# A change to a kernel

A Trainium2 kernel in raw Bass. Each change is traced through the code before it is run; then its result is given, and at the end why.

## The inputs

From the reference program:

~~~python
D_MODEL = 1024
BATCH = 1
SEQ = 512
DEPTH = 2
GRID_W = 64
CTX_LEN = 256
N_MIXERS = 2
RMS_EPS = 1e-6
RW_HEAD = 64
RW_WIDTH = D_MODEL
RW_HEADS = RW_WIDTH // RW_HEAD
W_LORA = 64
A_LORA = 64
RW_IN_COLS = 4 * RW_WIDTH + 2 * (W_LORA + A_LORA)
RW_MIX_COLS = 3 * RW_WIDTH + 2 * (W_LORA + A_LORA)
GN_EPS = 64e-5
DA_HEADS = 8
DA_HEAD = 64
DA_VHEAD = 2 * DA_HEAD
DA_QW = DA_HEADS * 2 * DA_HEAD
DA_VW = DA_HEADS * DA_VHEAD
DA_GW = DA_VW
DA_IN_COLS = 2 * DA_QW + DA_VW + DA_GW
SUBLN_EPS = 1e-5
ROPE_THETA = 10000.0
ROPE_FREQS = DA_HEAD // 4
Q_BLOCK = 128
N_A = (DEPTH + 1) // 2
N_B = DEPTH // 2
EPS = 1e-6
N_MOD = 9
GROUP_W = 256
MIX_W = 4 * GROUP_W
FNET_HEADS = 4
FNET_HD = GROUP_W // FNET_HEADS
MLA_HEADS = 4
QK_NOPE = 64
QK_ROPE = 32
AXIS_ROPE = QK_ROPE // 2
V_HD = 64
Q_RANK = 192
KV_RANK = 128
ROPE_BASE = 10000.0
SGU_HEADS = 4
SGU_HD = GROUP_W // SGU_HEADS
SGU_CHUNK = 128
POOL_WINDOWS = (2, 4, 8, 16)
POOL_GROUPS = len(POOL_WINDOWS)
D_FF = 2816
OFF_F = 0
def setup_inputs(seed=0):
    out = dict(first_inputs(seed))
    for name, value in second_inputs(seed + 1).items():
        if name != "x":
            out[name + "_2"] = value
    return out
def setup_inputs(seed=0):
    import zlib
    import numpy as np
    out = dict(_drawn_inputs(seed))
    spreads = {}
    factors = {'norm_g': 6.042,
     'rw_w2': 44.588,
     'rw_a0': 7.036,
     'rw_a2': 7.198,
     'rw_gn_g': 64.0,
     'rw_gn_b': 64.0,
     'da_qn': 42.377,
     'da_kn': 49.826,
     'da_lam': 8.0,
     'da_subln': 177.336,
     'ctx_2': 64.0,
     'c_ctx_2': 20.191,
     'g_ffn1_2': 21.368,
     'g_q_2': 200.0,
     'w_uq_2': 10.314,
     'g_kv_2': 200.0,
     'g_sgu_2': 29.208,
     'b_sgu_2': 200.0,
     's_pool_2': 22.52,
     'g_ffn2_2': 22.216,
     'rw_kk': 6.877,
     'b_ada_2': 8.0,
     'w13_ffn1_2': 4.157,
     'w2_ffn1_2': 4.194,
     'g_mix_2': 6.58,
     'w_in_2': 2.972,
     'w_fnet_2': 23.799,
     'w_ukv_2': 3.398,
     'w_sgu_2': 8.0,
     'w_pool_2': 8.0,
     'w_out_2': 2.939,
     'w13_ffn2_2': 4.161,
     'w2_ffn2_2': 4.17}
    for name, (base, spread) in spreads.items():
        noise = np.random.default_rng([zlib.crc32(name.encode()), seed]).standard_normal(out[name].shape)
        drawn = base * np.exp(spread * noise) if base else spread * noise
        out[name] = jnp.asarray(drawn.astype(out[name].dtype))
    for name, factor in factors.items():
        out[name] = (out[name] * factor).astype(out[name].dtype)
    return out
~~~

## The kernel

This version passes the check below. Parts that the changes do not touch are left out, as marked.

~~~python
import math
from contextlib import ExitStack
import concourse.bass as bass
import numpy as np
from concourse import mybir
from concourse.alu_op_type import AluOpType as ALU
F32 = mybir.dt.float32
ACT = mybir.ActivationFunctionType
AX = mybir.AxisListType.X
P = 128
D = 1024
KT = D // P
# ... lines 13 to 15 left out
NB = T // P
# ... lines 17 to 42 left out
    up, lo = same & (col > row), same & (row > col)
    def level(n):
        two = row // (2 * n) == col // (2 * n)
        low = two & (row % (2 * n) >= n) & (col % (2 * n) < n)
        return low, low.T
    low1, up1 = level(1)
    t["neg_level1"] = f(-np.concatenate([up1, low1, up1], 1).astype(np.float32))
    t["levels"] = f(np.concatenate([m for n in INV_LEVELS for m in level(n)], 1))
    t["strict"] = f(np.concatenate([up, lo], 1))
    incl = np.concatenate([same & (col >= row), same & (row >= col)], 1).astype(np.float32)
    t["incl"] = f(incl)
    t["neg_incl"] = f(-incl)
    def rotation(n, half):
        m = np.zeros((P, P), np.float32)
        for p in range(n):
            if p % (2 * half) < half:
                m[p + half, p] = -1.0
            else:
                m[p - half, p] = 1.0
        return m
    t["rot_da"] = rotation(P, 16)
    rot = rotation(96, 8)
    rot[:HD, :] = 0
    rot[:, :HD] = 0
    t["rot_mla"] = rot
    eps = np.zeros((P, 8), np.float32)
    eps[:] = [1e-6, 1e-5, 64e-5, 1e-12, 0, 0, 0, 0]
    t["eps"] = eps
    t["chunk_reset"] = np.broadcast_to(f((np.arange(T) % CH != 0)[None]), (P, T)).copy()
    return t
def phase_tables():
    t = {}
    n = np.arange(LAT)
    rowid, colid = (n // 64).astype(np.float32), (n % 64).astype(np.float32)
    def rope(dim_half, theta_inv, parts):
        cos, sin = np.ones((P, LAT), np.float32), np.zeros((P, LAT), np.float32)
        for p in parts:
            d = p % (4 * dim_half)
            ids = rowid if d // (2 * dim_half) == 0 else colid
            ang = ids * theta_inv[d % dim_half]
            cos[p], sin[p] = np.cos(ang), np.sin(ang)
        return np.concatenate([cos, sin], 1)
    inv = (np.float32(10000.0) ** (-np.arange(16, dtype=np.float32) / np.float32(16))).astype(np.float32)
    t["rope_da"] = rope(16, inv, range(P))
    inv2 = (np.float32(10000.0) ** (-np.arange(0, 16, 2, dtype=np.float32) / np.float32(16))).astype(np.float32)
    t["rope_mla"] = rope(8, inv2, range(64, 96))
    c = np.arange(HD)
    ang = 2 * np.pi * ((c[:, None] * c[None]) % HD) / HD
    z = np.zeros((HD, HD))
    cs = [np.block([[m, z], [z, m]]) for m in (np.cos(ang), np.sin(ang))]
    t["dft_head"] = np.concatenate(cs, 1).astype(np.float32)
    for name, L in (("dft_lat", LAT), ("dft_ctx", CTX)):
        i = np.arange(L)
        a = 2 * np.pi * ((i[:, None] * i[None]) % L) / L
        s = 1.0 / math.sqrt(L * HD)
        both = np.stack([np.cos(a) * s, -np.sin(a) * s], 0).reshape(2, L // P, P, L)
        t[name] = both.transpose(2, 0, 1, 3).reshape(P, -1).astype(np.float32)
    inv_count = np.zeros((P, 2, T), np.float32)
    for g, w in enumerate((2, 4, 8, 16)):
        for c0, L in BOTH:
            i = np.arange(L)
            lo_, hi_ = np.clip(i - w // 2, 0, L), np.clip(i - w // 2 + w, 0, L)
            inv_count[HD * (g % 2):HD * (g % 2) + HD, g // 2, c0:c0 + L] = 1.0 / (hi_ - lo_)
    t["inv_count"] = inv_count.reshape(P, 2 * T)
    return t
def offsets(tables):
    out, at = {}, 0
    for k, v in tables.items():
        out[k] = (at, v.shape[1])
        at += v.shape[1]
    return out, at
PARAMS = (
    [("silu_in", 32)]
    + [("norm_g", 16), ("lora_mu", 2), ("da_qn", 1), ("da_kn", 1), ("da_subln", 1)]
    + [("ada_b", 48), ("pair", PAIRS * 12)]
    + [("b_ada_2", 144), ("g_ffn1", 16), ("g_mix", 16), ("g_ffn2", 16), ("g_final", 8)]
    + [("g_q", 4), ("g_kv", 2), ("g_sgu", 4), ("s_pool", 4)]
)
PARAM_AT, N_PARAM = {}, 0
for _n, _w in PARAMS:
    PARAM_AT[_n] = (N_PARAM, _w)
    N_PARAM += _w
(MU_R, MU_K, MU_V, W0_F, W0_B, A0_F, A0_B, KKW, KAW, RKW, GNG, GNB) = range(12)
# ... lines 126 to 132 stand in the diff
    def __init__(self, eng, own, i=0):
        self.eng, self.own, self.i, self.count = eng, own, i, {}
    def mark(self, ins, sig=None):
        sig = sig or self.own
        ins.then_inc(sig.h, 1)
        self.count[sig] = self.count.get(sig, 0) + 1
        return sig
    def __call__(self, ins, sig=None):
        sig = self.mark(ins, sig)
        self.eng.wait_ge(sig.h, sig.at(self.i, self.count[sig]))
    def end(self):
        for sig, n in self.count.items():
            assert n == sig.per, f"{sig.name}: {n} a turn, stated {sig.per}"
class Kernel:
    def __init__(self, nc, stack, dram):
        self.nc, self.stack, self.dram = nc, stack, dram
        self.signals = {}
        sb = lambda name, n: stack.enter_context(nc.sbuf_tensor(name, [P, n], F32))
        self.const_at, n_const = offsets(constant_tables())
        self.phase_at, _ = offsets(phase_tables())
        self.consts = sb("consts", n_const)
        self.params = sb("params", N_PARAM)
        self.X = sb("x_res", KT * T)
        self.HN = sb("x_normed", KT * T)
        self.ring = sb("weight_ring", 2 * FT * 256)
        self.mods = sb("mods", 192 * 2)
        self.small = sb("small", 512)
        self.arena_n = 24448
        self.arena = sb("arena", self.arena_n)
        self.PS = stack.enter_context(nc.psum_tensor("banks", [P, 8 * PSUM_BANK], F32))
    def sig(self, name, per=1):
        if name not in self.signals:
            self.signals[name] = Signal(self.nc, self.stack, name)
        s = self.signals[name]
        s.per = per
        return s
    def advance(self, turns, *sigs):
        for s in sigs:
            s.base += s.per * turns
    def const(self, name):
        at, n = self.const_at[name]
        return self.consts[:, at:at + n]
    def par(self, name):
        at, n = PARAM_AT[name]
        return self.params[:, at:at + n]
    def x3(self, t):
        return t[:, :].rearrange("p (k n) -> p k n", n=T)
    def carve(self, region, sizes):
        out, at = [], 0
        for n in sizes:
            out.append(region[:, at:at + n])
            at += n
        assert at <= region.shape[1], (at, region.shape)
        return out
    def load_constants(self):
        nc = self.nc
        loaded = self.sig("constants_loaded", 64)
        zeroed = self.sig("zeroed")
        X3 = self.x3(self.X)
        with nc.Block() as block:
            @block.sync
            def _(sp):
                sp.dma_start(self.consts[:, :], self.dram["consts"]).then_inc(loaded.h, 16)
                sp.dma_start(self.params[:, :], self.dram["params"]).then_inc(loaded.h, 16)
                sp.dma_start(X3[:, :, 0:LAT], self.dram["x_t"]).then_inc(loaded.h, 16)
                sp.dma_start(X3[:, :, LAT:T], self.dram["ctx_t"]).then_inc(loaded.h, 16)
                sp.wait_ge(loaded.h, loaded.at(0, 64))
        self.advance(1, loaded)
    def conditioning(self, name, n_tiles, silu_at, bias, out):
        nc, PS = self.nc, self.PS
        turns = n_tiles // 8
        w = [self.sig(f"ada_w_ready{s}", 16) for s in range(2)]
        mm = [self.sig(f"ada_row_done{s}") for s in range(2)]
        rowc = [self.sig(f"ada_row_copied{s}") for s in range(2)]
        tr = [self.sig(f"ada_transposed{s}") for s in range(2)]
        ev = [self.sig(f"ada_tile_out{s}") for s in range(2)]
        silu_ready = self.sig("silu_ready")
        W = [self.ring[:, s * 5632:s * 5632 + 4096].rearrange("p (k n) -> p k n", n=512) for s in range(2)]
        sil = self.small[:, 0:16]
        rows = self.arena[0:2, 0:1024].rearrange("p (s n) -> p s n", n=512)
        ident = self.const("ident")
        src = self.dram[name]
        with nc.Block() as block:
            @block.sync
            def _(sp):
                with sp.Fori(0, turns) as i:
                    for s in range(2):
                        sp.wait_ge(mm[s].h, mm[s].at(i, 0))
                        sp.dma_start(W[s], src[bass.ds(2 * i + s, 1)].rearrange("a p k n -> p (a k) n")).then_inc(w[s].h, 16)
            @block.scalar
            def _(act):
                nc.scalar.activation(sil, self.par("silu_in")[:, silu_at:silu_at + 16], ACT.Silu).then_inc(silu_ready.h, 1)
                with act.Fori(0, turns) as i:
                    for s in range(2):
                        act.wait_ge(mm[s].h, mm[s].at(i, 1))
                        act.wait_ge(tr[s].h, tr[s].at(i, 0))
                        nc.scalar.copy(rows[:, s, :], PS[0:2, s * 512:s * 512 + 512]).then_inc(rowc[s].h, 1)
            @block.tensor
            def _(pe):
                pe.wait_ge(silu_ready.h, silu_ready.at(0, 1))
                with pe.Fori(0, turns) as i:
                    for s in range(2):
                        pe.wait_ge(w[s].h, w[s].at(i, 16))
                        pe.wait_ge(rowc[s].h, rowc[s].at(i, 0))
                        for k in range(KT):
                            ins = nc.tensor.matmul(PS[0:2, s * 512:s * 512 + 512], sil[:, 2 * k:2 * k + 2], W[s][:, k, :],
                                                   start=k == 0, stop=k == KT - 1)
                        ins.then_inc(mm[s].h, 1)
                    for s in range(2):
                        pe.wait_ge(rowc[s].h, rowc[s].at(i, 1))
                        pe.wait_ge(ev[s].h, ev[s].at(i, 0))
                        for j in range(4):
                            o = (2 + s) * 512 + 2 * j
                            ins = nc.tensor.matmul(PS[:, o:o + 2], rows[:, s, j * P:j * P + P], ident[0:2, 0:2], start=True, stop=True)
                        ins.then_inc(tr[s].h, 1)
            @block.vector
            def _(dve):
                with dve.Fori(0, turns) as i:
                    for s in range(2):
                        dve.wait_ge(tr[s].h, tr[s].at(i, 1))
                        o = (2 + s) * 512
                        nc.vector.tensor_tensor(
                            out[:, bass.ds(8 * i + 4 * s, 4), :],
                            PS[:, o:o + 8].rearrange("p (j c) -> p j c", c=2),
                            bias[:, bass.ds(8 * i + 4 * s, 4)].unsqueeze(2).broadcast_to([P, 4, 2]),
                            ALU.add).then_inc(ev[s].h, 1)
        self.advance(turns, *w, *mm, *rowc, *tr, *ev)
        self.advance(1, silu_ready)
    def norm(self, segs, gain, shift, scale, out, eps_col=0):
        nc, PS = self.nc, self.PS
        X, C = self.x3(self.X), segs[-1][0] + segs[-1][1]
        sq_ready, acc_ready = self.sig("squares_ready"), self.sig("squares_added")
        sum_done, std_ready = self.sig("norm_sum_done"), self.sig("norm_std_ready")
        hat_ready, gain_ready, own = self.sig("normed_ready"), self.sig("norm_gain_ready"), self.sig("dve_order")
        out_ready = self.sig("norm_out_ready")
        acc, rstd, s0, s1, A = self.carve(self.arena, [T, T, T, T, 16])
        sq = [s0, s1]
        A = A.rearrange("p (k c) -> p k c", c=2)
        ones, eps = self.const("ones"), self.const("eps")[:, eps_col:eps_col + 1]
        with nc.Block() as block:
            @block.scalar
            def _(act):
                for k in range(1, KT):
                    if k > 2:
                        act.wait_ge(acc_ready.h, acc_ready.at(0, k - 2))
# ... lines 278 to 315 left out
    def linear(self, name, n_groups, kt, x, segs, kind, out=None, gate=None, index=None):
# ... lines 317 to 335 left out
        with nc.Block() as block:
            @block.sync
            def _(sp):
                def load(i, s):
                    sp.wait_ge(mm[s].h, mm[s].at(i, 0))
                    g = src[index, bass.ds(2 * i + s, 1)] if index is not None else src[bass.ds(2 * i + s, 1)]
                    sp.dma_start(W[s], g.rearrange("a p k n -> p (a k) n")).then_inc(w[s].h, 16)
                run(sp, load)
# ... lines 344 to 402 left out
    def half_gate(self, gate):
        nc, done = self.nc, self.sig("half_gate_ready")
# ... lines 405 to 411 left out
    def final(self, src):
        nc, stored = self.nc, self.sig("stored", 16)
        with nc.Block() as block:
            @block.sync
            def _(sp):
                sp.dma_start(self.dram["out"], src).then_inc(stored.h, 16)
                sp.wait_ge(stored.h, stored.at(0, 16))
        self.advance(1, stored)
# ... lines 420 to 428 left out
    def lora_inputs(self):
# ... lines 430 to 435 left out
        own, shifted, tanh_ready = self.sig("dve_order"), self.sig("lora_shifted"), self.sig("lora_tanh_ready")
# ... lines 437 to 452 left out
    def rwkv(self):
# ... lines 454 to 490 left out
        sig = self.sig
        w_ready, pads = sig("pair_w_ready", 32), sig("pads_zeroed")
        proj_done, u_copied, gate_ready = sig("proj_done", 4), sig("u_copied", 3), sig("gate_silu_ready")
        cur_ready, lora_done, rates_ready = sig("pair_params_ready"), sig("lora_done", 4), sig("rates_ready", 4)
        ksq_ready, kss_done, knorm_ready = sig("k_square_ready"), sig("k_sum_done"), sig("k_norm_ready")
        bsq_ready, bsum_done = sig("bonus_ready"), sig("bonus_sum_done")
        L_ready, exp_ready, streams = sig("log_decay_ready", 2), sig("exps_ready", 8), sig("streams_ready", 2)
        a_done, m_done, a_copied = sig("a_products_done", NB), sig("m_products_done", NB), sig("a_copied", NB)
        aoff_ready, xt_ready, m_ready = sig("a_levels_ready", 5 * NB), sig("inverse_updated", 6 * NB), sig("m_masked", NB)
        z_done, z_copied, xz_done = sig("z_done", 5 * NB), sig("z_copied", 5 * NB), sig("xz_done", 5 * NB)
        hats_ready, tr_done, tm_ready = sig("hats_ready", NB), sig("transposed", NB), sig("time_major_ready", NB)
        g_done, g_ready, y_done, y_ready = sig("g_done", NB), sig("g_ready", NB), sig("y_done", NB), sig("y_ready", NB)
        out_done, o_copied, block_ready = sig("block_products_done", NB), sig("o_copied", NB), sig("block_ready", NB)
        scan_done, state_ready = sig("scan_done", 22), sig("state_ready", 22)
        oscan_done, o_ready, osum_done = sig("o_scan_done"), sig("o_ready"), sig("o_sum_done")
        osq_ready, ovar_done, ostd_ready = sig("o_square_ready"), sig("o_var_done"), sig("o_std_ready")
        pair_done = sig("pair_done")
        own = sig("dve_order", 136)
        mm, tt = nc.tensor.matmul, nc.vector.tensor_tensor
        pairs = [(s, d) for s in range(1, NCH) for d in range(2)]
        with nc.Block() as block:
            @block.sync
            def _(sp):
                with sp.Fori(0, PAIRS) as i:
                    sp.wait_ge(proj_done.h, proj_done.at(i, 0))
                    sp.dma_start(Wp, self.dram["rw_pair"][bass.ds(i, 1)].rearrange("a p k n -> p (a k) n")).then_inc(w_ready.h, 16)
                    sp.wait_ge(lora_done.h, lora_done.at(i, 0))
                    sp.dma_start(W2, self.dram["rw_lora2"][bass.ds(i, 1)].rearrange("a p n -> p (a n)")).then_inc(w_ready.h, 16)
            @block.gpsimd
            def _(pool):
                with pool.Fori(0, PAIRS) as i:
                    pool.wait_ge(pair_done.h, pair_done.at(i, 0))
# ... lines 523 to 526 left out
                    for b in range(NB):
                        pool.wait_ge(a_copied.h, a_copied.at(i, b + 1))
                        for l in range(5):
                            if b:
                                pool.wait_ge(z_done.h, z_done.at(i, 5 * b))
# ... lines 532 to 534 left out
            def _(pe):
                with pe.Fori(0, PAIRS) as i:
                    pe.wait_ge(pair_done.h, pair_done.at(i, 0))
                    pe.wait_ge(w_ready.h, w_ready.at(i, 32))
                    for j in range(4):
# ... lines 540 to 543 left out
                        ins.then_inc(proj_done.h, 1)
                    pe.wait_ge(u_copied.h, u_copied.at(i, 3))
                    pe.wait_ge(gate_ready.h, gate_ready.at(i, 1))
                    for q in range(4):
# ... lines 548 to 551 left out
                        ins.then_inc(lora_done.h, 1)
# ... lines 553 to 557 left out
                    pe.wait_ge(rates_ready.h, rates_ready.at(i, 4))
# ... lines 559 to 562 left out
                    for b in range(NB):
                        sl = slice(b * P, b * P + P)
                        if b:
                            pe.wait_ge(block_ready.h, block_ready.at(i, b))
                            pe.wait_ge(o_copied.h, o_copied.at(i, b))
# ... lines 568 to 580 left out
                        pe.wait_ge(hats_ready.h, hats_ready.at(i, b + 1))
# ... lines 582 to 592 left out
                        for l in range(5):
# ... lines 594 to 597 left out
                            ins.then_inc(z_done.h, 1)
                            pe.wait_ge(z_copied.h, z_copied.at(i, 5 * b + l + 1))
# ... lines 600 to 603 left out
                            ins.then_inc(xz_done.h, 1)
# ... lines 605 to 607 left out
                        ins.then_inc(g_done.h, 1)
                        pe.wait_ge(g_ready.h, g_ready.at(i, b + 1))
# ... lines 610 to 613 left out
                        ins.then_inc(y_done.h, 1)
                        pe.wait_ge(y_ready.h, y_ready.at(i, b + 1))
# ... lines 616 to 631 left out
                    pe.wait_ge(block_ready.h, block_ready.at(i, NB))
                    pe.wait_ge(o_copied.h, o_copied.at(i, NB))
                    for n, (s, d) in enumerate(pairs):
                        if n >= 2:
                            pe.wait_ge(state_ready.h, state_ready.at(i, n - 1))
                        mm(bank(d)[:, 0:P], Mst[:, ORDER[d][s], d], Nall[:, ORDER[d][s - 1], d], start=True, stop=True).then_inc(scan_done.h, 1)
                    pe.wait_ge(state_ready.h, state_ready.at(i, 22))
# ... lines 639 to 645 left out
                    pe.wait_ge(o_ready.h, o_ready.at(i, 1))
# ... lines 647 to 650 left out
            def _(act):
                with act.Fori(0, PAIRS) as i:
                    act.wait_ge(pads.h, pads.at(i, 1))
                    for j in range(3):
                        act.wait_ge(proj_done.h, proj_done.at(i, j + 1))
                        nc.scalar.copy(U[:, j, 1:1 + LAT], PS[:, j * 1024:j * 1024 + LAT])
                        nc.scalar.copy(U[:, j, LAT + 3:T + 3], PS[:, j * 1024 + LAT:j * 1024 + T]).then_inc(u_copied.h, 1)
                    act.wait_ge(proj_done.h, proj_done.at(i, 4))
                    nc.scalar.activation(Gs, PS[:, 3072:3072 + T], ACT.Silu).then_inc(gate_ready.h, 1)
                    act.wait_ge(cur_ready.h, cur_ready.at(i, 1))
                    for q in range(4):
                        act.wait_ge(lora_done.h, lora_done.at(i, q + 1))
                        dst = (sw if q < 2 else aD)[:, q % 2]
                        nc.scalar.activation(dst, PS[:, q * 1024:q * 1024 + T], ACT.Sigmoid, bias=cur[:, W0_F + q:W0_F + q + 1]).then_inc(rates_ready.h, 1)
# ... lines 665 to 674 left out
                    for b in range(NB):
# ... lines 676 to 678 left out
                        nc.scalar.copy(As, bk(0)[:, :, 2:4]).then_inc(a_copied.h, 1)
# ... lines 680 to 684 left out
                        for l in range(5):
                            act.wait_ge(z_done.h, z_done.at(i, 5 * b + l + 1))
                            if l:
                                act.wait_ge(xz_done.h, xz_done.at(i, 5 * b + l))
                            nc.scalar.copy(Z, bank(0).rearrange("p (h d n) -> p h d n", h=2, n=P)).then_inc(z_copied.h, 1)
                        act.wait_ge(g_done.h, g_done.at(i, b + 1))
                        nc.scalar.copy(GK[:, :, 0], bank(3)[:, 0:256].rearrange("p (d h n) -> p d h n", d=2, n=HD)).then_inc(g_ready.h, 1)
                        act.wait_ge(y_done.h, y_done.at(i, b + 1))
                        nc.scalar.copy(YY.rearrange("p d w h n -> p (d w h n)"), bank(4)).then_inc(y_ready.h, 1)
                        act.wait_ge(out_done.h, out_done.at(i, b + 1))
                        nc.scalar.copy(oT[:, b * P:b * P + P], bank(5)[:, 0:P]).then_inc(o_copied.h, 1)
# ... lines 696 to 698 left out
            def _(dve):
                with dve.Fori(0, PAIRS) as i:
# ... lines 701 to 704 left out
                    for j, (dst, m) in enumerate(((r, MU_R), (k, MU_K), (v, MU_V))):
                        dve.wait_ge(u_copied.h, u_copied.at(i, j + 1))
# ... lines 707 to 709 left out
                    for d in range(2):
                        dve.wait_ge(rates_ready.h, rates_ready.at(i, 3 + d))
# ... lines 712 to 744 left out
                    for b in range(NB):
# ... lines 746 to 749 left out
                        for w, src in enumerate((kb, bb)):
                            s_ = src[:, :, sl].rearrange("p d (c n) -> p d c n", c=2)
                            L(tt(hats[:, w], s_, ep, ALU.mult), hats_ready if w else None)
                        dve.wait_ge(a_copied.h, a_copied.at(i, b + 1))
# ... lines 754 to 761 left out
                        for l in range(5):
                            dve.wait_ge(xz_done.h, xz_done.at(i, 5 * b + l + 1))
# ... lines 764 to 775 left out
                        for c in range(2):
                            for d in range(2):
                                ins = nc.vector.scalar_tensor_tensor(Mst[:, 2 * b + c, d], ident, EPc[:, d, 2 * b + c:2 * b + c + 1],
                                                                     Mtmp[:, c, d], ALU.mult, ALU.add)
                                L(ins, block_ready if (c, d) == (1, 1) else None)
                    for n, (s, d) in enumerate(pairs):
                        dve.wait_ge(scan_done.h, scan_done.at(i, n + 1))
                        N_ = Nall[:, ORDER[d][s], d]
                        L(tt(N_, N_, bank(d)[:, 0:P], ALU.add), state_ready)
                    dve.wait_ge(o_copied.h, o_copied.at(i, NB))
                    dve.wait_ge(oscan_done.h, oscan_done.at(i, 1))
                    L(tt(oT, oT, bank(2, T), ALU.add), o_ready)
# ... lines 788 to 795 left out
                    L(tt(Y[:, bass.ds(i, 1), :].rearrange("p a n -> p (a n)"), oT, Gs, ALU.mult), pair_done)
                    self.own_turns = L.count[own]
                    L.end()
        self.advance(PAIRS, w_ready, pads, proj_done, u_copied, gate_ready, cur_ready, lora_done, rates_ready, ksq_ready,
                     kss_done, knorm_ready, bsq_ready, bsum_done, L_ready, exp_ready, streams, a_done, m_done, a_copied,
                     aoff_ready, xt_ready, m_ready, z_done, z_copied, xz_done, hats_ready, tr_done, tm_ready, g_done,
                     g_ready, y_done, y_ready, out_done, o_copied, block_ready, scan_done, state_ready, oscan_done,
                     o_ready, osum_done, osq_ready, ovar_done, ostd_ready, pair_done, own)
    def diff_attention(self):
# ... lines 805 to 825 left out
        sig = self.sig
        lam_loaded, lam_sums, lam_exps, lam_row, lam_bc = sig("lam_loaded", 32), sig("lam_sums"), sig("lam_exps"), sig("lam_row"), sig("lam_broadcast")
        lam_ready = sig("lam_ready")
        own = sig("dve_order")
        at, n = self.phase_at["rope_da"]
        with nc.Block() as block:
            @block.sync
            def _(sp):
                sp.dma_start(lamv, self.dram["da_lam"]).then_inc(lam_loaded.h, 16)
                sp.dma_start(rope, self.dram["tables"][:, at:at + n]).then_inc(lam_loaded.h, 16)
                sp.wait_ge(lam_loaded.h, lam_loaded.at(0, 32))
            @block.vector
            def _(dve):
                L = Chain(dve, own)
                dve.wait_ge(lam_loaded.h, lam_loaded.at(0, 32))
# ... lines 841 to 843 left out
                L(nc.vector.reduce_sum(lrow[:, 0:2], prod, axis=AX), lam_sums)
                dve.wait_ge(lam_exps.h, lam_exps.at(0, 1))
                L(tt(lrow[:, 4:5], lrow[:, 2:3], lrow[:, 3:4], ALU.subtract))
                L(nc.vector.tensor_scalar(lrow[:, 5:6], lrow[:, 4:5], lam_init, -1.0, ALU.add, ALU.mult), lam_row)
                dve.wait_ge(lam_bc.h, lam_bc.at(0, 1))
                L(nc.vector.tensor_copy(neg_lam, bank(0, 1)))
                L.mark(nc.vector.tensor_scalar_mul(subln, self.par("da_subln"), 1.0 - lam_init), lam_ready)
                self.advance(L.count[own], own)
            @block.scalar
            def _(act):
                act.wait_ge(lam_sums.h, lam_sums.at(0, 1))
                nc.scalar.activation(lrow[:, 2:4], lrow[:, 0:2], ACT.Exp).then_inc(lam_exps.h, 1)
            @block.tensor
            def _(pe):
                pe.wait_ge(lam_row.h, lam_row.at(0, 1))
                mm(bank(0, 1), ones[0:1, :], lrow[:, 5:6], start=True, stop=True).then_inc(lam_bc.h, 1)
        self.advance(1, lam_loaded, lam_sums, lam_exps, lam_row, lam_bc, lam_ready)
        QT = LAT // P
        w_ready, proj, qk_copied, v_copied, gate = sig("da_w_ready", 16), sig("da_proj_done", 4), sig("qk_copied", 2), sig("v_copied"), sig("da_gate_ready")
        sq_ready, sum_done, std_ready, qkn = sig("qk_squares_ready", 2), sig("qk_sums_done", 2), sig("qk_std_ready", 2), sig("qk_normed", 2)
        rot_done, roped = sig("qk_rotated", 2), sig("qk_roped", 2)
        vt_done, vt_ready = sig("v_transposed"), sig("v_time_major_ready")
        s_done, max_ready, p_ready, attn_ready = sig("scores_done", 2 * QT), sig("max_ready", 2 * QT), sig("probs_ready", 2 * QT), sig("attn_ready", QT)
        pt_done, at_ready = sig("attn_transposed", QT), sig("attn_t_ready", QT)
        pv_done, osq, osum, ostd, head_done = sig("pv_done"), sig("out_square_ready"), sig("out_sum_done"), sig("out_std_ready"), sig("head_done")
        own = sig("dve_order", 28)
        with nc.Block() as block:
            @block.sync
            def _(sp):
                with sp.Fori(0, 8) as i:
                    sp.wait_ge(proj.h, proj.at(i, 0))
                    sp.dma_start(W, self.dram["da_head"][bass.ds(i, 1)].rearrange("a p k n -> p (a k) n")).then_inc(w_ready.h, 16)
            @block.tensor
            def _(pe):
                with pe.Fori(0, 8) as i:
                    pe.wait_ge(head_done.h, head_done.at(i, 0))
# ... lines 880 to 891 left out
                    pe.wait_ge(v_copied.h, v_copied.at(i, 1))
# ... lines 893 to 910 left out
                    for q in range(QT):
                        if q + 1 < QT:
                            scores(q + 1)
                        pe.wait_ge(attn_ready.h, attn_ready.at(i, q + 1))
# ... lines 915 to 923 left out
                    ins.then_inc(pv_done.h, 1)
# ... lines 925 to 927 left out
            def _(act):
                with act.Fori(0, 8) as i:
                    act.wait_ge(proj.h, proj.at(i, 1))
                    nc.scalar.copy(QK[:, 0, 0:LAT], bank(0)).then_inc(qk_copied.h, 1)
                    act.wait_ge(proj.h, proj.at(i, 2))
                    nc.scalar.copy(QK[:, 1], bank(2, T)).then_inc(qk_copied.h, 1)
                    act.wait_ge(proj.h, proj.at(i, 3))
                    nc.scalar.copy(V, bank(4, T)).then_inc(v_copied.h, 1)
# ... lines 936 to 945 left out
                    for q in range(QT):
                        for c in range(2):
                            act.wait_ge(max_ready.h, max_ready.at(i, 2 * q + c + 1))
# ... lines 949 to 953 left out
                    act.wait_ge(pv_done.h, pv_done.at(i, 1))
# ... lines 955 to 958 left out
            def _(dve):
                with dve.Fori(0, 8) as i:
                    L = Chain(dve, own, i)
                    for j, n in enumerate((LAT, T)):
                        dve.wait_ge(qk_copied.h, qk_copied.at(i, j + 1))
# ... lines 964 to 973 left out
                    def maxima(q):
                        for c in range(2):
                            dve.wait_ge(s_done.h, s_done.at(i, 2 * q + c + 1))
                            L(nc.vector.reduce_max(stat[:, q, 4 + c:5 + c], bank(2 * c, T), axis=AX))
                            L(nc.vector.tensor_scalar_mul(stat[:, q, c:c + 1], stat[:, q, 4 + c:5 + c], -scale), max_ready)
                    maxima(0)
                    for q in range(QT):
# ... lines 981 to 988 left out
                        L(stt(attn[:, q % 2], Pf[:, q % 2, 0], stat[:, q, 6:7], Pf[:, q % 2, 1], ALU.mult, ALU.add), attn_ready)
# ... lines 990 to 992 left out
                    L(stt(Y[:, bass.ds(i, 1), :].rearrange("p a n -> p (a n)"), O, subln, G, ALU.mult, ALU.mult), head_done)
                    L.end()
        self.advance(8, w_ready, proj, qk_copied, v_copied, gate, sq_ready, sum_done, std_ready, qkn, rot_done, roped, vt_done,
                     vt_ready, s_done, max_ready, p_ready, attn_ready, pt_done, at_ready, pv_done, osq, osum, ostd, head_done, own)
    def load_context(self):
        nc, X3, loaded = self.nc, self.x3(self.X), self.sig("context_loaded", 16)
        with nc.Block() as block:
            @block.sync
            def _(sp):
                sp.dma_start(X3[:, :, LAT:T], self.dram["ctx2_t"]).then_inc(loaded.h, 16)
                sp.wait_ge(loaded.h, loaded.at(0, 16))
        self.advance(1, loaded)
    def mixers(self, layer, last):
# ... lines 1006 to 1012 left out
        loaded = self.sig("mix_tables_loaded", 96)
        with nc.Block() as block:
            @block.sync
            def _(sp):
                for name, dst in zip(names, tabs):
                    at, n = self.phase_at[name]
                    sp.dma_start(dst, self.dram["tables"][:, at:at + n]).then_inc(loaded.h, 16)
                sp.dma_start(mixw, self.dram["mix_w"][layer]).then_inc(loaded.h, 16)
                sp.wait_ge(loaded.h, loaded.at(0, 96))
# ... lines 1022 to 1027 left out
    def local_mixers(self, layer, last, MO, Z, R, tabs, fn, sgu, pool, bsg):
# ... lines 1029 to 1046 left out
        sig, mm, tt = self.sig, nc.tensor.matmul, nc.vector.tensor_tensor
        pooled, pool_done, pool_order = sig("pooled"), sig("pool_products_done"), sig("pool_order")
        zc_done, zc_copied = sig("head_dft_done"), sig("head_dft_copied")
        f_done, f_copied, fw_done, fw_out = sig("fourier_done"), sig("fourier_copied"), sig("fourier_mixed"), sig("fourier_out")
        gelu, vsq, vsum, vstd, vn = sig("gelu_ready"), sig("v_square_ready"), sig("v_sum_done"), sig("v_std_ready"), sig("v_normed")
        vt_done, vt_ready, sg_done, sg_out = sig("v_blocks_transposed"), sig("v_blocks_ready"), sig("gates_done"), sig("gates_out")
        pw_done, own = sig("pool_mixed"), sig("dve_order")
        with nc.Block() as block:
            @block.gpsimd
            def _(gp):
                L = Chain(gp, pool_order)
# ... lines 1058 to 1076 left out
                L.mark(nc.gpsimd.tensor_copy(PA[:, 0:1], PA[:, 1:2]), pooled)
                self.advance(L.count[pool_order], pool_order)
            @block.tensor
            def _(pe):
# ... lines 1081 to 1119 left out
                pe.wait_ge(pooled.h, pooled.at(0, 1))
# ... lines 1121 to 1174 left out
        self.advance(1, pooled)
    def latent_attention(self, layer, last, MO, Z, R, rope, uq, ukv):
# ... lines 1177 to 1192 left out
        sig, mm, tt, stt = self.sig, nc.tensor.matmul, nc.vector.tensor_tensor, nc.vector.scalar_tensor_tensor
        sq, sums, std, normed = sig("low_rank_squares"), sig("low_rank_sums"), sig("low_rank_std"), sig("low_rank_normed")
        kr_rot, kr_ready = sig("rope_key_rotated"), sig("rope_key_ready")
        q_done, q_copied, q_rot, q_ready = sig("q_heads_done"), sig("q_heads_copied"), sig("q_heads_rotated"), sig("q_heads_ready")
        k_done, k_copied, v_done, v_copied2 = sig("k_heads_done"), sig("k_heads_copied"), sig("v_blocks_done"), sig("v_blocks_copied")
        s_done, mx, p_ready, pn = sig("mla_scores_done"), sig("mla_max_ready"), sig("mla_probs_ready"), sig("mla_probs_normed")
        pt_done, at_ready, pv_done, o_out = sig("mla_probs_transposed"), sig("mla_probs_t_ready"), sig("mla_pv_done"), sig("mla_out")
        own = sig("dve_order")
        units = [(h, qt) for h in range(4) for qt in range(C // P)]
        key_tiles = lambda qt: list(range(NB)) if qt < LAT // P else list(range(LAT // P, NB))
        with nc.Block() as block:
            @block.tensor
            def _(pe):
# ... lines 1206 to 1258 left out
                def values(u):
                    h, qt = units[u]
                    hs = slice(HD * (h % 2), HD * (h % 2) + HD)
                    pe.wait_ge(at_ready.h, at_ready.at(0, u + 1))
                    if u >= 2:
                        pe.wait_ge(o_out.h, o_out.at(0, u - 1))
                    kts = key_tiles(qt)
                    for t in kts:
                        ins = mm(PS[hs, (6 + u % 2) * 512:(6 + u % 2) * 512 + P], Vt[:, t, HD * h:HD * h + HD], AT[:, u % 2, t * P:t * P + P],
                                 start=t == kts[0], stop=t == kts[-1])
                    ins.then_inc(pv_done.h, 1)
                scores(0)
                for u in range(len(units)):
# ... lines 1272 to 1274 left out
                    if u:
                        values(u - 1)
                values(len(units) - 1)
            @block.scalar
            def _(act):
# ... lines 1280 to 1302 left out
                for u in range(len(units)):
# ... lines 1304 to 1307 left out
                    if u >= 2:
                        act.wait_ge(pv_done.h, pv_done.at(0, u - 1))
                    nc.scalar.copy(AT[:, u % 2, ks], bank(4, T)[:, ks]).then_inc(at_ready.h, 1)
            @block.vector
            def _(dve):
# ... lines 1313 to 1345 left out
                def out(u):
                    h, qt = units[u]
                    hs = slice(HD * (h % 2), HD * (h % 2) + HD)
                    dve.wait_ge(pv_done.h, pv_done.at(0, u + 1))
# ... lines 1350 to 1364 left out
        self.advance(len(units), s_done, mx, p_ready, pn, pt_done, at_ready, pv_done, o_out)
def build(nc, dram, upto="all"):
    with ExitStack() as stack:
        K = Kernel(nc, stack, dram)
# ... lines 1369 to 1425 left out
def packed(i):
# ... lines 1427 to 1429 left out
    out["consts"] = cat(list(constant_tables().values()), 1)
# ... lines 1431 to 1439 left out
    lora2 = np.stack([a["rw_w2"][0].reshape(P, C), a["rw_a2"][0].reshape(P, C)], 0)
# ... lines 1441 to 1445 left out
    for n in (1, 2):
        w13 = a[f"w13_ffn{n}_2"].reshape(DEPTH, KT, P, 2, FT, P)
        out[f"w13_{n}"] = np.ascontiguousarray(w13.transpose(0, 4, 2, 1, 3, 5)).reshape(DEPTH, FT, P, KT, 2 * P)
        out[f"w2_{n}"] = np.stack([group_columns(w, FT, 256) for w in a[f"w2_ffn{n}_2"]])
# ... lines 1450 to 1452 left out
    out["w_in"] = np.stack([group_columns(w, KT, 256) for w in w_in])
    out["w_out"] = np.stack([group_columns(w, KT, 256) for w in a["w_out_2"]])
# ... lines 1455 to 1468 left out
    out["tables"] = cat(list(phase_tables().values()), 1)
    s1 = np.stack([columns(a["c"]), columns(a["c_ctx"])], 2).reshape(P, 16)
    s2 = np.stack([columns(a["c_2"]), columns(a["c_ctx_2"])], 2).reshape(P, 16)
# ... lines 1472 to 1476 left out
    cols = {
        "silu_in": cat([s1, s2], 1), "norm_g": columns(a["norm_g"]), "lora_mu": columns(mu[3 * C:]),
        "da_qn": twice(a["da_qn"][0]), "da_kn": twice(a["da_kn"][0]), "da_subln": columns(a["da_subln"]),
        "ada_b": columns(a["ada_b"]), "pair": np.stack([columns(v) for v in per_pair], 2).reshape(P, -1),
# ... lines 1481 to 1500 left out
~~~

## The check

Each version is built for the chip and then run in the instruction-level simulator with its race detector on. The run must end, and the outputs must be finite and agree with the reference within bounds. A version can fail by a data race, a semaphore race, a deadlock, NaN or inf, wrong values, a read of memory that it has not written, or a refusal by the build. The simulator fills memory that was never written with NaN and refuses most reads of bytes that still belong to an earlier tile.

## Change 1, to the kernel above

~~~diff
--- before.py
+++ after.py
@@ -126,7 +126,8 @@
 class Signal:
     def __init__(self, nc, stack, name):
         self.h = stack.enter_context(nc.semaphore(name))
-        self.name, self.base, self.per = name, 0, 1
+        self.name, self.base, self.per = name, 1, 1
+        nc.sync.sem_inc(self.h, 1)
     def at(self, i, k):
         return self.per * i + (self.base + k)
 class Chain:
~~~

### Trace

1. One hunk, in `Signal.__init__`. `self.base` starts at 1 instead of 0, and `nc.sync.sem_inc(self.h, 1)` is emitted on the sync queue when the signal is created. It touches every semaphore made through `Kernel.sig`. No buffer, PSUM bank, shape or index changes.

2. Arithmetic. `at` returns `self.per * i + (self.base + k)`, and `advance` does `s.base += s.per * turns`. `loaded` has per 64, so `loaded.at(0, 64)` is 65; one sync step plus four DMAs of 16 give 65. For `silu_ready`, `at(0, 1)` is 2: one from sync, one from the activation. `mm[s].at(0, 0)` is 1 and `at(turns-1, 1)` is turns+1, both reached. Since `sig` constructs a `Signal` only when `name not in self.signals`, a reused name such as `dve_order` gets no second step. Totals agree, and `Chain.end` compares only `sig.per`, which is untouched.

3. Can a shifted wait hang? The printed `sig(...)` calls stand before their `with nc.Block()`, so each sync step precedes sync's own body in that block. In `conditioning`, sync waits `mm[s].at(i, 0)`, 1 on the first trip, after its own step. PE waits `rowc[s].at(0, 0)` = 1 and `ev[s].at(0, 0)` = 1, and ACT waits `tr[s].at(0, 0)` = 1; sync supplies all of them without waiting on those engines. Nothing deadlocks.

4. Can a wait pass before its data is ready? Sync adds exactly 1. A value of at least 1+k therefore needs at least k producer increments, whether or not the sync step has landed. Data ordering survives, so wrong values and data races do not follow from the arithmetic.

5. DMA semaphores: `loaded`, `w[s]` and others hold 1 at their first DMA. The Trainium skill's page on DMA says a DMA semaphore must be 0 at first use and is waited on in multiples of 16. Here the waits become 65 and 17. The count still demands every engine's share: 17 is 1+16, so a partial DMA cannot meet it. Whether the builder or simulator enforces the convention is not printed; it remains a risk of refusal.

6. Is the sync step ordered with the other engines' increments? The end of `load_constants` shows that a block boundary orders earlier work: only sync waits on `loaded`, yet ACT reads `self.par("silu_in")` in the next block without such a wait. The new step, however, is emitted between two blocks, after the closing boundary of the earlier one. No printed line makes ACT, PE or DVE wait for sync between that step and the body. The Trainium skill's architecture page says the engines have their own instruction streams and synchronize only through semaphores.

7. In `conditioning` the exposure is small. `mm[s]` is incremented after PE waits for `w[s]`, whose DMA sync issues after its steps, so sync comes first. `rowc`, `tr` and `ev` follow that chain. `silu_ready` at 2 needs both increments in either order, so only one set meets it.

8. `norm` differs. Its printed signals are `squares_ready`, `squares_added` and more, and its opening is a scalar body, `for k in range(1, KT)`, with `if k > 2: act.wait_ge(acc_ready.h, acc_ready.at(0, k - 2))`. Trips k=1 and k=2 start with no wait; k=3 waits for `acc_ready` at 2. The lines that increment `sq_ready` are left out. If each trip marks it once, as two `sq` buffers suggest, ACT can add 2 before the sync step lands. A consumer's wait for `sq_ready.at(0, 1)` = 2 can then be met by sync plus the first square, or by both squares, unless left-out lines already order the consumer after the sync step.

9. The same form appears in printed lines at `pads`: ACT waits `pads.at(i, 1)`, 2 on the first trip, but there Pool adds once per trip, each time after its wait for `pair_done`, and that makes both steps necessary. `proj_done` also closes, because `w_ready` comes from sync. The exposed cases are blocks where sync has no body, a producer runs two steps ahead and nothing orders the consumer after the sync step, as may be so in `norm`. There a wait has alternative increments: harmless to the data by step 4, but an unordered increment to a race detector.

10. Weighing: counts, data ordering and progress all hold. What remains is one foreign increment per semaphore that no printed line orders with the producers of a block lacking a sync body. An entry barrier in `Block` would close it, but none is shown. The DMA start value of 1 is second. The forecast is a semaphore race, with a pass quite possible if block entry joins the engines.

Verdict before the run: it fails with a semaphore race (chance of passing: 40 in 100).

### Result

The version failed with a semaphore race.

~~~text
SemaphoreRace: Activation (I-5964) waits for semaphore $213 head_dft_done >= 2, which can be met by PE (I-5851) (incremented it to 1), PE (I-5853) (incremented it to 2) and also by PE (I-5851) (incremented it to 1), PE (I-5853) (incremented it to 2), PE (I-5855) (incremented it to 3), PE (I-5857) (incremented it to 4), PE (I-5859) (incremented it to 6): on hardware the wait may pass after either.
~~~

## Trying a fix

Step 8 found this: `head_dft_done` >= 2, awaited by Activation I-5964, is met by PE I-5851 and I-5853 without sync's step; the jump from 4 to 6 likely holds it. Every engine must wait for that step at creation, which covers all signals.

~~~diff
--- before.py
+++ after.py
@@ -129,4 +129,6 @@
         self.name, self.base, self.per = name, 1, 1
         nc.sync.sem_inc(self.h, 1)
+        for eng in (nc.sync, nc.tensor, nc.vector, nc.scalar, nc.gpsimd):
+            eng.wait_ge(self.h, 1)
     def at(self, i, k):
         return self.per * i + (self.base + k)
~~~

Each engine now waits for the count 1 before it can add to the semaphore, so sync's step precedes every producer, and a wait for 2 always means sync plus the first product. The new waits count only that step, and all later increments are ordered after it. Sync steps before it waits, so no deadlock follows. The remaining risks are a `sig` call inside an open block in left-out lines and waits emitted between blocks; both seem small. Chance of passing: 87 in 100.

The patched version passed the check.

The run confirms that making the engines wait for sync's step closes the race at every signal the check meets; the patched version was not run on a chip. It cures the ordering and keeps the change, with more order than needed: "Every engine must wait" is too strong, since the engines that increment a signal are enough. It gives up the engines' freedom to run ahead of sync when a signal is created.

## Why change 1 failed

An increment that a wait did not count is safe when it is ordered after the wait, or after the increments that the wait counted. Sync's step was ordered after neither; the message states the consequence. Before change 1, `base` was 0 and no sync step existed, so no later product could stand in for a step of sync's. By the code's arithmetic a late step only delays a wait (not run on a chip).

The trace in hindsight. Step 6 decided the case and step 8 gave the mechanism. Step 8's own site, `squares_ready`, rested on left-out lines and is not what the message names; by the message `head_dft_done` has the same form, though the lines that increment it are left out too. Step 4's arithmetic, that data stay ordered, holds. The result settles the open doubt of step 10: no entry barrier made the step ordered. Step 5's risk of refusal, a DMA semaphore holding 1, is in the patched version also, so the build and the simulator accept it; the skill page still forbids it, and a chip was not run.

To carry over. When a change adds a starting increment to semaphores, check, wherever later increments could meet a wait without it, that it is ordered before the other engines' first increments of that semaphore, not only that the totals agree. Where a wait needs every increment, as at `silu_ready`, the order does not matter. A step issued on one queue between two blocks is not by itself so ordered; a wait for it on each engine that increments the semaphore gives that order.
